# Dedicated buffers and an earlier split for the first two FFN up-projection units of each half, with the matching reordering on the scalar, GpSimd, tensor and sync queues

A Trainium2 kernel in raw Bass, reviewed for correctness before it was run.

## The reference

~~~python
import math
import jax, jax.numpy as jnp
from jax import lax
import numpy as np
D_MODEL = 1024
BATCH = 1
SEQ = 1024
DEPTH = 1
CHUNK = 64
D_MIX = D_MODEL
W_GROUP = D_MIX // 4
GMLP_GROUPS = 4
GMLP_DG = W_GROUP // GMLP_GROUPS
GMLP_CHUNK = 128
DSA_HEADS = 4
DSA_HEAD_DIM = W_GROUP // DSA_HEADS
IDX_HEADS = 8
IDX_DIM = 32
DSA_TOPK = 256
DSA_QBLK = 128
POOL_GROUPS = 4
POOL_DG = W_GROUP // POOL_GROUPS
POOL_WINDOWS = (2, 4, 8, 16)
SWA_HEADS = 4
SWA_KV_HEADS = 2
SWA_HEAD_DIM = W_GROUP // SWA_HEADS
SWA_WINDOW = 128
REL_BUCKETS = 32
REL_MAX_DIST = 1024
D_FF = 2816
CONV_WIDTH = 3
EPS = 1e-6
NEG_INF = -1e30
IN_WIDTHS = (2 * W_GROUP,
             W_GROUP, W_GROUP, W_GROUP,
             IDX_HEADS * IDX_DIM, IDX_DIM, IDX_HEADS,
             W_GROUP,
             W_GROUP,
             SWA_KV_HEADS * SWA_HEAD_DIM,
             SWA_KV_HEADS * SWA_HEAD_DIM)
N_IN = (2 * W_GROUP + 3 * W_GROUP + IDX_HEADS * IDX_DIM + IDX_DIM + IDX_HEADS
        + W_GROUP + W_GROUP + 2 * SWA_KV_HEADS * SWA_HEAD_DIM)
kernel_name = "hybrid_parallel_mixer_streaming_encoder"
def _rms(x):
    xf = x.astype(jnp.float32)
    return (xf * lax.rsqrt(jnp.mean(xf * xf, axis=-1, keepdims=True) + EPS)).astype(x.dtype)
def rms_norm(x, g):
    return _rms(x) * g
def rel_bucket(rel):
    nb = REL_BUCKETS // 2
    max_exact = nb // 2
    ret = jnp.where(rel > 0, nb, 0)
    n = jnp.abs(rel)
    nf = jnp.maximum(n, 1).astype(jnp.float32)
    large = max_exact + (jnp.log(nf / max_exact) / math.log(REL_MAX_DIST / max_exact)
                         * (nb - max_exact)).astype(jnp.int32)
    large = jnp.minimum(large, nb - 1)
    return ret + jnp.where(n < max_exact, n, large)
def gmlp_mixer(z, ws, bs):
    bsz, seq = z.shape[:2]
    z = jax.nn.gelu(z)
    u, vv = z[..., :W_GROUP], z[..., W_GROUP:]
    vf = vv.reshape(bsz, seq, GMLP_GROUPS, GMLP_DG).astype(jnp.float32)
    mu = vf.mean(-1, keepdims=True)
    var = jnp.mean((vf - mu) ** 2, axis=-1, keepdims=True)
    vn = ((vf - mu) * lax.rsqrt(var + EPS)).astype(z.dtype)
    vn = vn.reshape(bsz, seq // GMLP_CHUNK, GMLP_CHUNK, GMLP_GROUPS, GMLP_DG)
    pos_chunk = jnp.arange(GMLP_CHUNK) // CHUNK
    mask = pos_chunk[:, None] >= pos_chunk[None, :]
    s = jnp.einsum('gij,bnjgd->bnigd', jnp.where(mask, ws, 0), vn) + bs.T[:, :, None]
    return u * s.reshape(bsz, seq, W_GROUP)
def dsa_mixer(q, k, v, qi, ki, wi, rel_tab):
    bsz, seq = q.shape[:2]
    topk = min(DSA_TOPK, seq // 4)
    nblk = seq // DSA_QBLK
    key_chunk = jnp.arange(seq) // CHUNK
    def to_blocks(a):
        return jnp.moveaxis(a.reshape(bsz, nblk, DSA_QBLK, *a.shape[2:]), 1, 0)
    def one_block(args):
        qi_b, wi_b, q_b, blk = args
        qpos = blk * DSA_QBLK + jnp.arange(DSA_QBLK)
        qchunk = qpos // CHUNK
        admissible = key_chunk[None, :] <= qchunk[:, None]
        dots = jnp.einsum('bqhd,bsd->bqhs', qi_b, ki).astype(jnp.float32) * (IDX_DIM ** -0.5)
        score = jnp.einsum('bqh,bqhs->bqs', wi_b.astype(jnp.float32) * (IDX_HEADS ** -0.5),
                           jax.nn.relu(dots))
        score = jnp.where(admissible[None], score, -jnp.inf)
        _, idx = lax.top_k(score, topk)
        valid = (idx // CHUNK) <= qchunk[None, :, None]
        k_sel = jax.vmap(lambda a, i: a[i])(k, idx)
        v_sel = jax.vmap(lambda a, i: a[i])(v, idx)
        bias = rel_tab[rel_bucket(idx - qpos[None, :, None])]
        logits = (jnp.einsum('bqhd,bqkhd->bqhk', q_b, k_sel).astype(jnp.float32)
                  * (DSA_HEAD_DIM ** -0.5) + jnp.moveaxis(bias, -1, 2).astype(jnp.float32))
        logits = jnp.where(valid[:, :, None, :], logits, NEG_INF)
        p = jax.nn.softmax(logits, axis=-1)
        return jnp.einsum('bqhk,bqkhd->bqhd', p.astype(v.dtype), v_sel)
    outs = lax.map(one_block, (to_blocks(qi), to_blocks(wi), to_blocks(q), jnp.arange(nblk)))
    return jnp.moveaxis(outs, 0, 1).reshape(bsz, seq, DSA_HEADS * DSA_HEAD_DIM)
def pool_mixer(z, w, scale):
    bsz, seq = z.shape[:2]
    zf = z.astype(jnp.float32)
    cs = jnp.cumsum(zf, axis=1)
    count = jnp.arange(1, seq + 1, dtype=jnp.float32)[:, None]
    outs = []
    for g, win in enumerate(POOL_WINDOWS):
        sl = slice(g * POOL_DG, (g + 1) * POOL_DG)
        c_g = cs[..., sl]
        lower = jnp.pad(c_g, ((0, 0), (win, 0), (0, 0)))[:, :seq]
        outs.append((c_g - lower) / jnp.minimum(count, win) - zf[..., sl])
    pooled = jnp.concatenate(outs, axis=-1).astype(z.dtype).reshape(bsz, seq, POOL_GROUPS, POOL_DG)
    y = jnp.einsum('bsgc,gcd->bsgd', pooled, w).reshape(bsz, seq, W_GROUP)
    return y * scale
def _shift_chunks(a, s):
    if s == 0:
        return a
    pad = [(0, 0)] * a.ndim
    pad[1] = (s, 0)
    return jnp.pad(a, pad)[:, :a.shape[1]]
def swa_mixer(q, k, v, sinks, rel_tab):
    bsz, seq = q.shape[:2]
    nc = seq // CHUNK
    nband = SWA_WINDOW // CHUNK
    gq = SWA_HEADS // SWA_KV_HEADS
    qc = q.reshape(bsz, nc, CHUNK, SWA_KV_HEADS, gq, SWA_HEAD_DIM)
    kc = k.reshape(bsz, nc, CHUNK, SWA_KV_HEADS, SWA_HEAD_DIM)
    vc = v.reshape(bsz, nc, CHUNK, SWA_KV_HEADS, SWA_HEAD_DIM)
    kb = jnp.concatenate([_shift_chunks(kc, s) for s in range(nband - 1, -1, -1)], axis=2)
    vb = jnp.concatenate([_shift_chunks(vc, s) for s in range(nband - 1, -1, -1)], axis=2)
    i = jnp.arange(CHUNK)[:, None]
    j = jnp.arange(nband * CHUNK)[None, :]
    rel = j - (nband - 1) * CHUNK - i
    bias = jnp.moveaxis(rel_tab[rel_bucket(rel)], -1, 0).reshape(
        SWA_KV_HEADS, gq, CHUNK, nband * CHUNK).astype(jnp.float32)
    logits = (jnp.einsum('bnqkgd,bnjkd->bnkgqj', qc, kb).astype(jnp.float32)
              * (SWA_HEAD_DIM ** -0.5) + bias)
    key_chunk = jnp.arange(nc)[:, None] - (nband - 1) + (jnp.arange(nband * CHUNK) // CHUNK)[None, :]
    logits = jnp.where((key_chunk >= 0)[None, :, None, None, None, :], logits, NEG_INF)
    sink = sinks.astype(jnp.float32).reshape(SWA_KV_HEADS, gq)[:, :, None, None]
    m = jnp.maximum(logits.max(-1, keepdims=True), sink)
    e = jnp.exp(logits - m)
    p = e / (e.sum(-1, keepdims=True) + jnp.exp(sink - m))
    out = jnp.einsum('bnkgqj,bnjkd->bnqkgd', p.astype(v.dtype), vb)
    return out.reshape(bsz, seq, SWA_HEADS * SWA_HEAD_DIM)
def conv_glu(h, w_up, conv_w, conv_b, w_down):
    a, gate = jnp.split(h @ w_up, 2, axis=-1)
    a = lax.conv_general_dilated(a, conv_w[:, None, :], window_strides=(1,),
                                 padding=((CONV_WIDTH - 1, 0),),
                                 dimension_numbers=('NWC', 'WIO', 'NWC'),
                                 feature_group_count=D_FF) + conv_b
    return (jax.nn.gelu(a) * gate) @ w_down
def setup_inputs(seed: int = 0) -> dict:
    key = jax.random.key(seed)
    ks = jax.random.split(key, 20)
    def nrm(k, shape, s):
        return jax.random.normal(k, shape, jnp.float32) * s
    return {
        "x": nrm(ks[0], (BATCH, SEQ, D_MODEL), 1.0),
        "c": nrm(ks[1], (BATCH, D_MODEL), 1.0),
        "w_ada": nrm(ks[2], (DEPTH, D_MODEL, 6 * D_MODEL), 0.5 * D_MODEL ** -0.5),
        "b_ada": nrm(ks[3], (DEPTH, 6 * D_MODEL), 0.01),
        "norm1_g": 1.0 + nrm(ks[4], (DEPTH, D_MODEL), 0.02),
        "norm2_g": 1.0 + nrm(ks[5], (DEPTH, D_MODEL), 0.02),
        "w_in": nrm(ks[6], (DEPTH, D_MODEL, N_IN), D_MODEL ** -0.5),
        "gmlp_ws": nrm(ks[7], (DEPTH, GMLP_GROUPS, GMLP_CHUNK, GMLP_CHUNK), GMLP_CHUNK ** -0.5),
        "gmlp_bs": 1.0 + nrm(ks[8], (DEPTH, GMLP_GROUPS, GMLP_CHUNK), 0.02),
        "pool_w": nrm(ks[9], (DEPTH, POOL_GROUPS, POOL_DG, POOL_DG), POOL_DG ** -0.5),
        "pool_scale": 0.5 + nrm(ks[10], (DEPTH, W_GROUP), 0.1),
        "swa_sinks": nrm(ks[11], (DEPTH, SWA_HEADS), 0.5),
        "rel_bias": nrm(ks[12], (REL_BUCKETS, DSA_HEADS + SWA_HEADS), 0.5),
        "mix_out_g": 1.0 + nrm(ks[13], (DEPTH, D_MIX), 0.02),
        "w_out": nrm(ks[14], (DEPTH, D_MIX, D_MODEL), D_MIX ** -0.5),
        "ffn_w_up": nrm(ks[15], (DEPTH, D_MODEL, 2 * D_FF), D_MODEL ** -0.5),
        "ffn_conv_w": nrm(ks[16], (DEPTH, CONV_WIDTH, D_FF), CONV_WIDTH ** -0.5),
        "ffn_conv_b": nrm(ks[17], (DEPTH, D_FF), 0.01),
        "ffn_w_down": nrm(ks[18], (DEPTH, D_FF, D_MODEL), D_FF ** -0.5),
        "final_g": 1.0 + nrm(ks[19], (D_MODEL,), 0.02),
    }
def reference(x, c, w_ada, b_ada, norm1_g, norm2_g, w_in, gmlp_ws, gmlp_bs, pool_w, pool_scale,
              swa_sinks, rel_bias, mix_out_g, w_out, ffn_w_up, ffn_conv_w, ffn_conv_b, ffn_w_down,
              final_g):
    bsz, seq, _ = x.shape
    offs = np.cumsum(IN_WIDTHS)[:-1].tolist()
    cond = jax.nn.silu(c)
    for l in range(DEPTH):
        mod = cond @ w_ada[l] + b_ada[l]
        sh1, sc1, g1, sh2, sc2, g2 = [m[:, None, :] for m in jnp.split(mod, 6, axis=-1)]
        h = rms_norm(x, norm1_g[l]) * (1.0 + sc1) + sh1
        z = h @ w_in[l]
        za, zq, zk, zv, zqi, zki, zwi, zc, zdq, zdk, zdv = jnp.split(z, offs, axis=-1)
        ya = gmlp_mixer(za, gmlp_ws[l], gmlp_bs[l])
        yb = dsa_mixer(zq.reshape(bsz, seq, DSA_HEADS, DSA_HEAD_DIM),
                       zk.reshape(bsz, seq, DSA_HEADS, DSA_HEAD_DIM),
                       zv.reshape(bsz, seq, DSA_HEADS, DSA_HEAD_DIM),
                       zqi.reshape(bsz, seq, IDX_HEADS, IDX_DIM), zki, zwi,
                       rel_bias[:, :DSA_HEADS])
        yc = pool_mixer(zc, pool_w[l], pool_scale[l])
        yd = swa_mixer(zdq.reshape(bsz, seq, SWA_HEADS, SWA_HEAD_DIM),
                       zdk.reshape(bsz, seq, SWA_KV_HEADS, SWA_HEAD_DIM),
                       zdv.reshape(bsz, seq, SWA_KV_HEADS, SWA_HEAD_DIM),
                       swa_sinks[l], rel_bias[:, DSA_HEADS:])
        y = _rms(jnp.stack([ya, yb, yc, yd], axis=2)).reshape(bsz, seq, D_MIX) * mix_out_g[l]
        x = x + g1 * (y @ w_out[l])
        h = rms_norm(x, norm2_g[l]) * (1.0 + sc2) + sh2
        x = x + g2 * conv_glu(h, ffn_w_up[l], ffn_conv_w[l], ffn_conv_b[l], ffn_w_down[l])
    return rms_norm(x, final_g)
_drawn_inputs = setup_inputs
def setup_inputs(seed=0):
    import zlib
    import numpy as np
    out = dict(_drawn_inputs(seed))
    spreads = {}
    factors = {'b_ada': 3.544,
     'norm1_g': 5.956,
     'norm2_g': 8.0,
     'gmlp_bs': 8.0,
     'swa_sinks': 8.0,
     'mix_out_g': 8.0,
     'ffn_conv_b': 8.0,
     'final_g': 2.83}
    for name, (base, spread) in spreads.items():
        noise = np.random.default_rng([zlib.crc32(name.encode()), seed]).standard_normal(out[name].shape)
        drawn = base * np.exp(spread * noise) if base else spread * noise
        out[name] = __import__('jax').numpy.asarray(drawn.astype(out[name].dtype))
    for name, factor in factors.items():
        out[name] = (out[name] * factor).astype(out[name].dtype)
    return out
~~~

## The kernel before

This version passed the check below.

Parts that the change does not touch are left out, as marked.

~~~python
from contextlib import ExitStack
import numpy as np
import concourse.bass as bass
from concourse import mybir
F32 = mybir.dt.float32
F32R = mybir.dt.float32r
F16 = mybir.dt.float16
I32 = mybir.dt.int32
U8 = mybir.dt.uint8
ALU = mybir.AluOpType
ACT = mybir.ActivationFunctionType
AX = mybir.AxisListType.X
P = 128
D = 1024
S = 1024
KD = D // P
NBLK = S // P
HALF = 512
HB = HALF // P
W = 256
DFF = 2816
NF = DFF // P
GROUPS = (8, 8, 6)
EPS = 1e-6
NEG = -1e30
IDX_HEADS, IDX_DIM = 8, 32
HEADS, HD = 4, 64
TOPK = 256
ROUNDS = TOPK // 8
DROP_BLOCK = 2
DROP_ROUNDS = (3 * P - TOPK) // 8
NO_KEY = -3.0e38
TAKEN = -3.4e38
TAKEN_BELOW = -3.2e38
U_QI, U_KIWI, U_Q, U_K, U_V, U_C, U_DQ, U_DK, U_DV, U_A = 0, 2, 3, 5, 7, 9, 11, 13, 14, 15
N_IN = 19
N_OUT = KD
N_FFN = 2 * NF + len(GROUPS) * KD
N_HALF = N_OUT + N_FFN
N_UNITS = N_IN + N_HALF
WI_COL = 32
TOP_BLOCKS = range(2, NBLK)
LATE_BLOCKS = range(HB, NBLK)
SEARCHES = (range(4, 6), range(6, 8))
SEARCH_STEPS = 35
BASE = 16512
# ... lines 47 to 55 left out
def build(nc, a, out):
    with ExitStack() as ctx:
        def at(name, shape, offset):
            return nc.alloc_sbuf_tensor_at(name, shape, F32, offset=BASE + offset)
        def sem(name):
            return ctx.enter_context(nc.semaphore(name))
        RA, RB, RC, RD, RE, RG, RH = 0, 65536, 98304, 131072, 155648, 163840, 180736
        RM = RH + 24576
# ... lines 64 to 102 left out
        za_t = at("za_t", [P, 4, S], RC)
        kiwi = at("kiwi", [P, S], RC)
        stage = [at("stage_0", [P, S], RC + 24704), at("stage_1", [P, S], RC + 4096),
                 at("stage_2", [P, S], RC + 8192)]
        zc = [at("zc_0", [P, 16 + S], RC + 16384), at("zc_1", [P, 16 + S], RC + 20544)]
        y = at("y", [P, NBLK, D], RC)
        logit_late = at("logit_late", [P, 3, S], RC)
        qk_f = at("qk_f", [P, S], RD)
        qk_hi = at("qk_hi", [P, S], RD + 4096)
        qk_lo = at("qk_lo", [P, S], RD + 8192)
        k_st = at("k_st", [P, HEADS, S], RD)
        v = at("v", [P, NBLK, W], RD + 16384)
        w_ada0 = at("w_ada0", [P, 2, 2, D], RD)
        w_first = [at(f"w_first_{i}", [P, 2, KD, P], o) for i, o in enumerate((RD + 16384, RD + 24576, RG))]
        qi_lo = at("qi_lo", [P, 2, S], RD + 16384)
        w_ada1 = at("w_ada1", [P, 2, D], RE)
        pool_w = at("pool_w", [P, 2, P], RE)
        bias_m = at("bias_m", [P, 2, S], RE)
        bias_e = at("bias_e", [P, 2, HALF], RE)
        p_t = at("p_t", [P, 2, HB, P], RE + 4096)
        diag_y = at("diag_y", [P, 4, HB, P], RB + 4096)
        gmlp_junk = at("gmlp_junk", [P, HB, W], RB + 12288)
        sum2 = at("sum2", [P, HALF], RB + 28672)
        onehot = at("onehot", [32, S + P], RG)
        fbias = at("fbias", [HEADS * 2, S + P], RG + 4608)
        SC, n_sc = score_columns()
        score = at("score", [P, n_sc], RG)
        flags = nc.alloc_sbuf_tensor_at("flags", [P, S], F16, offset=BASE + RG)
        unread_of = [nc.alloc_sbuf_tensor_at(f"unread_{i}", [P, 2, S], U8, offset=BASE + o)
                     for i, o in enumerate((RC + 28800, RG))]
        junk_late = nc.alloc_sbuf_tensor_at("junk_late", [P, 4, W], U8, offset=BASE + RG + 2048)
# ... lines 134 to 184 left out
        ps = ctx.enter_context(nc.psum_tensor("ps", [P, 8, 512], F32))
# ... lines 186 to 189 left out
        f_dram = nc.dram_tensor("f_dram", (8, S + P), F32, kind="Internal")
        bias_rows = bass.AP(tensor=f_dram, offset=0, ap=[[1, P], [S + P, HEADS], [1, HALF]])
        qi_dram = nc.dram_tensor("qi_dram", (2, IDX_HEADS, IDX_DIM, S), F32, kind="Internal")
        qk_dram = nc.dram_tensor("qk_dram", (2, 2 * HEADS, HD, S), F32, kind="Internal")
# ... lines 194 to 312 left out
        DOTS = dot_chunks()
# ... lines 314 to 327 left out
        N_SEQ = N_IN + 2 * N_HALF
        N_FIRST = 4
        DOT_UNIT = 5
        DOT_STEPS = len(DOTS) // IDX_HEADS
        FIN_BANKS = (4, 0)
        FIRST_LATE = HEADS * HB
        U_POOL = 14
        GATE_BANKS = (2, 3, 6, 7)
        Y_BANKS = ((6, 7, 2, 3, 4, 5, 0, 1), (6, 7, 0, 1, 6, 7, 0, 1))
        Y_GROUPS = (0, 2, 3, 1)
        Y_ORDER = tuple(2 * m + i for m in Y_GROUPS for i in range(2))
        PAIRS = 2 * HB
        BEHIND = 2
        ADA_UNIT = 3
        EARLY = [b for b in TOP_BLOCKS if b not in LATE_BLOCKS]
        TOP_STEPS = N_IN - DOT_UNIT
# ... lines 344 to 353 left out
        def q_place(b):
            return 2 * (b // HB) + b % 2
        def sq_bank(h, g):
            return 4 if (h, g) == (0, 2) else 0
        def late_chunk(I, c):
            return FIRST_LATE + 2 * (I - FIRST_LATE) + c
        def load_queries(queue, b):
            for part in range(2):
                for j in range(2):
                    queue.dma_start(q_st[q_place(b)][HD * j:HD * j + HD, part],
                                  qk_dram.ap()[part, 0:HEADS].rearrange("h d s -> d h s")[:, :, P * b:P * b + P]
                                  ).then_inc(q_loaded[b % 2], 16)
        def raw_ready(n):
            return w_loaded[n % 2], 16 * (n // 2 + 1)
        block = ctx.enter_context(nc.Block())
        @block.sync
        def _(sp):
# ... lines 371 to 380 left out
            def load(n):
                if n >= 2:
                    sp.wait_ge(w_lo_ready, n - 1)
                sp.dma_start(w_raw[:, n % 2], w[n]).then_inc(w_loaded[n % 2], 16)
            wa = a["w_ada"].rearrange("(c p) d -> p c d", p=P)
            def load_ada(i):
# ... lines 387 to 408 left out
            load(5)
            sp.wait_ge(unit_done, 2)
            for n in range(ADA_UNIT, N_IN):
                if n >= N_FIRST:
                    load(n + 2)
                for c in (16 + 2 * (n - ADA_UNIT), 17 + 2 * (n - ADA_UNIT)):
                    if c >= 18:
                        sp.wait_ge(ada_rest_summed, c - 17)
                    sp.dma_start(w_ada1[:, c % 2], wa[:, c]).then_inc(ada_w_rest[c % 2], 16)
            sp.wait_ge(unit_done, N_IN)
            sp.wait_ge(bias_row_stored, 16)
            sp.dma_start(swa_bias[:], bass.AP(tensor=f_dram, offset=HEADS * (S + P), ap=[[1, P], [S + P, HEADS], [1, 2 * P]])).then_inc(swa_table_loaded, 16)
# ... lines 421 to 424 left out
            for b in range(2):
                sp.wait_ge(dsa_logits_ready, HEADS * (b + 1))
                load_queries(sp, b + 2)
            def loads(first, count, h):
                with sp.Fori(0, count // 2, 1) as i:
                    for j in range(2):
                        sp.wait_ge(w_lo_ready, first + j - 1 + 2 * i)
                        sp.dma_start(w_raw[:, (first + j) % 2], w[first - N_HALF * h + j + 2 * i]
                                     ).then_inc(w_loaded[(first + j) % 2], 16)
            def bias_slice(I):
                b, hd = I // HEADS, I % HEADS
                sp.dma_start(bias_m[:, I % 2, 0:P * (b + 1)],
                             bass.AP(tensor=f_dram, offset=hd * (S + P), ap=[[1, P], [1, P * (b + 1)]])
                             ).then_inc(bias_slice_loaded[I % 2], 16)
            (_, _, nu1, _, _), (_, nf2, nu2, nd2, _) = group_bases(0)[1:]
            loads(N_IN + 2, nu1 - N_IN, 0)
            sp.wait_ge(y_turned, KD)
            load_queries(sp, HB)
            sp.wait_ge(dsa_biased, FIRST_LATE)
            for I in range(FIRST_LATE, FIRST_LATE + 2):
                bias_slice(I)
            loads(nu1 + 2, nu2 - nu1, 0)
            sp.wait_ge(unit_done, nu2)
            load_queries(sp, HB + 1)
            for k in range(2 * nf2 + KD):
                if nu2 + k + 2 < nd2 + KD:
                    load(nu2 + k + 2)
                if 1 <= k < 15:
                    sp.wait_ge(dsa_biased, FIRST_LATE + k)
                    bias_slice(FIRST_LATE + k + 1)
                if k == 5:
                    sp.wait_ge(dsa_logits_ready, FIRST_LATE + HEADS)
                    load_queries(sp, HB + 2)
                if k == 9:
                    sp.wait_ge(dsa_logits_ready, FIRST_LATE + 2 * HEADS)
                    sp.wait_ge(q_loaded[1], 64 * 3)
                    load_queries(sp, HB + 3)
# ... lines 462 to 465 left out
            for n in range(N_SEQ, N_SEQ + 2):
                sp.wait_ge(w_lo_ready, n - 1)
                sp.dma_start(w_raw[:, n % 2], w[0]).then_inc(w_loaded[n % 2], 16)
        @block.gpsimd
        def _(pool):
            def w_lo_unit(slot, ready, i=None):
                pool.wait_ge(w_hi_ready, ready)
                pool.tensor_tensor(r(w_lo[:, slot]), w_raw[:, slot], w_hi[:, slot],
                                   ALU.subtract).then_inc(w_lo_ready, 1)
            def lo(n):
                hi_t, lo_t = w_of(n)
                pool.wait_ge(w_hi_ready, n + 1)
                pool.tensor_tensor(r(lo_t), w_raw[:, n % 2], hi_t, ALU.subtract).then_inc(w_lo_ready, 1)
            def plink(ins):
                link(pool, pool_chain, ins)
            def doubled(src, win, dst, row):
                plink(pool.tensor_tensor(dst[row:P, 2 * win - 1:], src[row:P, 2 * win - 1:],
                                         src[row:P, win - 1:16 + S - win], ALU.add))
            def pool_out(tile, row, sums):
                rows = slice(row, row + 64)
                plink(pool.tensor_tensor(sums[rows, 16:32], sums[rows, 16:32], pool_c[rows, tile], ALU.mult))
# ... lines 487 to 493 left out
            pool.wait_ge(consts_set, 3)
            pool.wait_ge(w_lo_ready, N_FIRST)
            pool.memset(ws_t[64:128, :, 0:64], 0.0).then_inc(consts_set, 1)
            pool.wait_ge(consts_set, 4)
# ... lines 498 to 503 left out
            def query_key_lo(n):
                pool.wait_ge(qk_hi_ready, n - U_Q + 1)
                if n > U_Q:
                    pool.wait_ge(qk_stored, 32 * (n - U_Q))
                pool.tensor_tensor(qk_lo[:], qk_f[:], qk_hi[:], ALU.subtract).then_inc(qk_lo_ready, 1)
            ada_products(ADA_UNIT)
            query_key_lo(U_Q)
            for n in range(N_FIRST, N_IN):
                if n == U_C:
                    pool.wait_ge(norm_lo, N1)
                    pool.memset(zc[0][:, 0:16], 0.0).then_inc(pool_padded, 1)
                    pool.memset(zc[1][:, 0:16], 0.0).then_inc(pool_padded, 1)
# ... lines 516 to 519 left out
                if n >= U_POOL:
                    pool.wait_ge(w_lo_ready, n + 2)
                if n == U_POOL:
                    pool.wait_ge(unit_out, U_C + 2)
# ... lines 524 to 546 left out
            def masked_bias(I):
                b, hd = I // HEADS, I % HEADS
                if I >= 10:
                    pool.wait_ge(dsa_biased, I - 1)
                pool.tensor_tensor(bias_e[:, I % 2, 0:P * (b + 1)], backwards(bias_0[:, hd, 0:P * (b + 1)]),
                                   score[:, SC[b]:SC[b] + P * (b + 1)], ALU.add).then_inc(bias_and_mask, 1)
# ... lines 553 to 564 left out
                                         gm[:, b, W:].rearrange("p (g c) -> p g c", c=64),
                                         st3[:, 4 * b:4 * b + 4].unsqueeze(2).to_broadcast([P, 4, 64]), ALU.subtract))
                pool.tensor_tensor(gm_sq[:, b % 2], vn[:, b], vn[:, b], ALU.mult).then_inc(ln_centred, 1)
            for h in range(2):
                nb = half_base(h)
                def pairs(base, count):
                    with pool.Fori(0, count, 1) as i:
                        for j in (2, 3):
                            w_lo_unit((base + j) % 2, base + j + 1 + 2 * i)
                if h == 0:
                    lo(N_IN + 1)
                    tables_ready(0)
                    pool.wait_ge(pool_done, 2)
                    for I in range(HEADS * 2, FIRST_LATE):
                        masked_bias(I)
                pairs(nb, N_OUT // 2)
                for g, nf, nu, nd, f0 in group_bases(h):
                    F = 2 + NF * h + f0
                    if (h, g) == (0, 2):
                        late_masked_bias(FIRST_LATE)
                        for f in range(nf):
                            for j in range(2):
                                late_masked_bias(FIRST_LATE + 2 * f + j + 1)
                                n = nu + 2 * f + j + 2
                                w_lo_unit(n % 2, n + 1)
                            pool.wait_ge(act_hi_ready, F + f + 1)
                            pool.tensor_tensor(r(act_lo[:, f]), act_f[:, f % 2], act_hi[:, f], ALU.subtract).then_inc(act_lo_ready, 1)
                        for k in range(KD):
                            if 2 * nf + k + 1 < FIRST_LATE:
                                late_masked_bias(FIRST_LATE + 2 * nf + k + 1)
                            w_lo_unit((nd + k + 2) % 2, nd + k + 3)
                        continue
                    with pool.Fori(0, nf // 2, 1) as i:
                        for u in range(2):
# ... lines 599 to 601 left out
                            pool.tensor_tensor(r(act_lo[:, u + 2 * i]), act_f[:, u], act_hi[:, u + 2 * i],
                                               ALU.subtract).then_inc(act_lo_ready, 1)
                    pairs(nd, KD // 2)
        @block.scalar
        def _(act):
            def split_hi(slot, ready_sem, ready, used):
                act.wait_ge(ready_sem, ready)
                if used is not None:
                    act.wait_ge(unit_done, used)
                act.activation(r(w_hi[:, slot]), w_raw[:, slot], ACT.Copy).then_inc(w_hi_ready, 1)
            def hi(n):
                rs, rv = raw_ready(n)
                act.wait_ge(rs, rv)
                if n > N_FIRST:
                    act.wait_ge(unit_done, n - 1)
                act.activation(r(w_of(n)[0]), w_raw[:, n % 2], ACT.Copy).then_inc(w_hi_ready, 1)
            def hi_in(n, i, step=2):
                rs, rv = raw_ready(n)
                split_hi(n % 2, rs, rv + 8 * step * i, n - 1 + step * i)
            act.wait_ge(c_loaded, 16)
            act.activation(cond[:], cond[:], ACT.Silu).then_inc(cond_ready, 1)
            for n in range(KD):
# ... lines 624 to 626 left out
                act.activation(sq_x[:, n % 2], x_sb[:, n], ACT.Square, scale=D ** -0.5).then_inc(squares_ready, 1)
            def root(m, bank, blocks=HB):
                act.wait_ge(mean_square, m + 1)
                act.activation(root_s[:, 0:blocks], ps[:, bank, 0:blocks], ACT.Sqrt, bias=eps[:]).then_inc(root_ready, 1)
            root(0, 4, NBLK)
            hi(0)
            hi(1)
            act.wait_ge(rms_spread, 1)
            act.activation(rms_x[:], ps[:, 4:6].rearrange("p b c -> p (b c)"), ACT.Copy).then_inc(rms_kept, 1)
            def split_tiles(t0, n0, count, tmp, hi_t, bias):
                for g in range(count):
                    act.wait_ge(norm_scaled, t0 + g + 1)
# ... lines 639 to 649 left out
            def relus(quad):
# ... lines 651 to 656 left out
                if b + 2 < NBLK and DOTS[i + 1][0] != b:
                    stack_queries(b + 2)
            def pool_scale(row, sums, win):
                rows = slice(row, row + 64)
                act.activation(sums[rows, 32:], sums[rows, 32:], ACT.Copy, scale=1.0 / win).then_inc(pool_scaled, 1)
            def v_evac(g):
                act.wait_ge(v_turned, g + 1)
                col, blk = g // 2, HB * (g % 2)
                dst = v[:, blk:blk + HB, P * col:P * col + P] if col < 2 else dv[:, blk:blk + HB]
                act.activation(dst, ps[:, 4 + g % 3].rearrange("p (b c) -> p b c", b=HB), ACT.Copy).then_inc(v_out, 1)
            def stack_queries(b):
                for j, part in enumerate((0, 1, 0)):
# ... lines 669 to 671 left out
            def evac(n):
                act.wait_ge(unit_done, n + 1)
                src = ps[:, bank_of(n):bank_of(n) + 2].rearrange("p b c -> p (b c)")
                f = ACT.Copy
# ... lines 676 to 789 left out
            for h in range(2):
                nb = half_base(h)
                def exps(i):
                    b = i // 2
                    for e in range(2):
                        hd = 2 * (i % 2) + e
                        I = HEADS * b + hd
# ... lines 797 to 800 left out
                def probs_back(i, e):
# ... lines 802 to 805 left out
                    act.activation(p_t[:, e, 0:b + 1], ps[:, 1].rearrange("p (h c) -> p h c", h=4)[:, 0:b + 1],
                                   ACT.Copy).then_inc(dsa_probs, 1)
                squared = 12 * h
                def y_squares(b, groups, unread_):
# ... lines 810 to 816 left out
                def late_squares(b):
                    act.wait_ge(dsa_out_ready, b + 1)
                    y_squares(b, range(4), junk_late)
                def y_roots(cols, done):
                    act.wait_ge(y_squares_ready, done)
                    act.activation(y_root[:, cols], y_sum[:, cols], ACT.Sqrt, bias=eps[:], scale=1.0 / W).then_inc(y_root_ready, 1)
                def scale_late_rows(positions):
                    act.wait_ge(y_inverted, 2)
                    for m_ in positions:
# ... lines 826 to 829 left out
                        ins.then_inc(y_scaled_act, 1)
                def result(hh, g):
                    act.wait_ge(final_ready, KD * hh + g + 1)
                    act.dma_start(out.rearrange("(k p) s -> p k s", p=P)[:, g, HALF * hh:HALF * hh + HALF],
                                  fin_o[:, g]).then_inc(out_stored, 16)
# ... lines 835 to 840 left out
                def late_probs(I):
                    for c in range(2):
# ... lines 843 to 846 left out
                        act.activation(p_late[:, c, 0:m], ps[:, 6].rearrange("p (h c) -> p h c", h=4)[:, 0:m],
                                       ACT.Copy).then_inc(dsa_probs, 1)
                def swa_pool_squares(b):
                    act.wait_ge(swa_out_ready, b + 1)
# ... lines 851 to 892 left out
                for i, g in enumerate(Y_ORDER):
                    act.wait_ge(y_turned, KD * h + i + 1)
                    act.activation(r(y_hi[:, g]), ps[:, Y_BANKS[h][i]], ACT.Copy, scale=mix_g[:, g:g + 1]).then_inc(norm_hi, 1)
                def square(g, j, J, q, bank):
                    act.wait_ge(squares_added, q - 1)
                    act.wait_ge(residual_added, J + 3)
                    act.activation(ps[:, bank + j], x2_of[h][:, g], ACT.Square, scale=D ** -0.5).then_inc(squares_ready, 1)
                def column_loop(base, J, q0, bank):
                    with act.Fori(0, KD // 2, 1) as i:
                        for j in range(2):
                            hi_in(base + 2 + j, i)
                            if q0:
                                square(j + 2 * i, j, J + j + 2 * i, q0 + j + 2 * i, bank)
                def split_unit(n):
                    rs, rv = raw_ready(n)
                    split_hi(n % 2, rs, rv, n - 1)
                J = 4 * KD * h
                if h == 0:
                    column_loop(nb, J, s0 - KD, sq_bank(0, None))
                else:
                    root(2, FIN_BANKS[0])
                    for g in range(KD):
                        split_unit(nb + 2 + g)
                        square(g, g % 2, J + g, s0 - KD + g, sq_bank(1, None))
                        result(0, g)
                root(1 + 2 * h, 6)
                split_tiles(N1 + KD * h, n0 + KD, KD, h2_t_of[h], lambda g: h2_hi[:, g],
                            lambda g: mod[:, 3 * KD + g:3 * KD + g + 1])
                if h == 1:
                    act.wait_ge(out_stored, 16 * KD)
                def conv_input(f, row, u):
                    act.wait_ge(conv_done, f - 1)
                    act.activation(conv_in[:, u, 0:2], halo[:, row], ACT.Copy).then_inc(halo_in, 1)
                    act.wait_ge(halo_in, f + 1)
                    act.activation(conv_in[:, u, 2:], ps[:, u], ACT.Copy)
                    act.activation(halo[:, row], ps[:, u, HALF - 2:], ACT.Copy).then_inc(halo_out, 1)
                    act.wait_ge(halo_out, f + 1)
                    act.activation(ps[:, u], ps[:, u], ACT.Identity, bias=conv_w[:, row, 3:4],
                                   scale=conv_w[:, row, 2:3]).then_inc(conv_in_ready, 1)
                def gelu(f, u):
                    act.wait_ge(conv_done, f + 1)
                    act.wait_ge(act_ready, f - 1)
                    act.activation(conv_t[:, u], ps[:, u], ACT.Gelu_apprx_tanh).then_inc(gelu_ready, 1)
                def act_split(f, tile, u):
                    act.wait_ge(act_ready, f + 1)
                    act.activation(r(act_hi[:, tile]), act_f[:, u], ACT.Copy).then_inc(act_hi_ready, 1)
                for g, nf, nu, nd, f0 in group_bases(h):
                    F = 2 + NF * h + f0
                    if (h, g) == (0, 2):
                        for f in range(nf):
                            I = FIRST_LATE + 2 * f
# ... lines 944 to 955 left out
                        for k in range(KD):
                            I = FIRST_LATE + 2 * nf + k
                            if 0 < k < 6:
                                late_probs(I - 2)
                            if k < 4:
                                late_exp(I)
                            if k == 6:
                                late_squares(NBLK - 1)
                                y_roots(slice(0, 16), 28)
                            if k == 7:
                                scale_late_rows((2, 3))
                            split_unit(nd + k + 2)
                            square(k, k % 2, J + 8 + 8 * g + k, s0 + k, sq_bank(0, 2))
                            if k == 3:
                                late_squares(NBLK - 2)
                        continue
                    with act.Fori(0, nf // 2, 1) as i:
                        for u in range(2):
                            f = F + u + 2 * i
                            hi_in(nu + 2 + 2 * u, i, 4)
                            conv_input(f, f0 + u + 2 * i, u)
                            gelu(f, u)
                            hi_in(nu + 3 + 2 * u, i, 4)
                            act_split(f, u + 2 * i, u)
                    column_loop(nd, J + 8 + 8 * g, s0 if g == 2 else 0, sq_bank(h, g))
            root(4, FIN_BANKS[1])
            for g in range(KD):
                result(1, g)
            act.wait_ge(out_stored, 16 * 2 * KD)
        @block.vector
        def _(dve):
            def vlink(ins):
                link(dve, dve_chain, ins)
            def add_squares(n0, count, ring, acc):
                for n in range(n0, n0 + count):
                    dve.wait_ge(squares_ready, n + 1)
# ... lines 992 to 1007 left out
            def scaled(i):
                if i >= 2:
                    dve.wait_ge(norm_lo, i - 1)
                    dve.wait_ge(norm_hi, i - 1)
                dve.scalar_tensor_tensor(out=h_t[:, i % 2], in0=x_sb[:, i], scalar=scale_g[:, 0, i:i + 1], in1=rms_x[:],
                                         op0=ALU.mult, op1=ALU.mult).then_inc(norm_scaled, 1)
            def rest(i):
                dve.wait_ge(norm_hi, i + 1)
                dve.scalar_tensor_tensor(out=r(h_lo[:, i]), in0=h_t[:, i % 2], scalar=mod[:, i:i + 1], in1=h_hi[:, i],
                                         op0=ALU.add, op1=ALU.subtract).then_inc(norm_lo, 1)
            vlink(dve.memset(sum_x[:], 0.0))
            add_squares(0, 2, sq_x, sum_x[:])
# ... lines 1020 to 1043 left out
            dve.wait_ge(params_loaded, 16 * 8)
            def split_tiles(t0, n0, count, make, tmp, lo_t, shift):
                if n0:
                    dve.wait_ge(norm_lo, n0)
                make(0).then_inc(norm_scaled, 1)
                for g in range(count):
                    if g + 1 < count:
                        if g >= 1:
                            dve.wait_ge(norm_lo, n0 + g)
                        make(g + 1).then_inc(norm_scaled, 1)
                    dve.wait_ge(norm_hi, n0 + g + 1)
                    lo_, hi_ = lo_t(g)
                    dve.scalar_tensor_tensor(out=r(lo_), in0=tmp[:, g % 2], scalar=shift(g), in1=hi_,
                                             op0=ALU.add, op1=ALU.subtract).then_inc(norm_lo, 1)
            for n in range(2):
                dve.wait_ge(unit_out, n + 1)
                dve.tensor_tensor(r(qi_lo[:, n]), ps[:, 2 * n:2 * n + 2].rearrange("p b c -> p (b c)"), qi_hi[:, n],
                                  ALU.subtract).then_inc(qi_lo_ready, 1)
            dve.wait_ge(unit_out, U_KIWI + 1)
            dve.tensor_tensor(r(ki_st[2 * IDX_DIM:]), ps[0:IDX_DIM, bank_of(U_KIWI):bank_of(U_KIWI) + 2].rearrange("p b c -> p (b c)"),
                              ki_st[0:IDX_DIM], ALU.subtract).then_inc(ki_lo_ready, 1)
            dve.wait_ge(wi_turned, 1)
            for cols, scale in ((slice(0, 1), -IDX_HEADS ** -0.5), (slice(1, 6), IDX_HEADS ** -0.5)):
# ... lines 1067 to 1260 left out
            for h in range(2):
                nb = half_base(h)
                x2 = x2_of[h]
                def soft(i):
# ... lines 1265 to 1270 left out
                    for e in range(2):
                        hd = 2 * (i % 2) + e
                        I = HEADS * b + hd
# ... lines 1274 to 1285 left out
                    for e in range(2):
                        hd = 2 * (i % 2) + e
                        I = HEADS * b + hd
# ... lines 1289 to 1450 left out
                for g, nf, nu, nd, f0 in group_bases(h):
                    F = 2 + NF * h + f0
# ... lines 1453 to 1464 left out
                    for f in range(nf):
                        I = FIRST_LATE + 2 * f
# ... lines 1467 to 1485 left out
        def _(pe):
# ... lines 1487 to 1653 left out
            for h in range(2):
                def logits(i):
                    b, t = i // 2, i % 2
                    I = HEADS * b + 2 * t
# ... lines 1658 to 1667 left out
                def turn(i, e):
                    I = 2 * i + e
# ... lines 1670 to 1718 left out
                for i, g in enumerate(Y_ORDER):
                    if h == 0 and i == 0:
                        pe.wait_ge(gmlp_out, 4)
                    if h == 0 and i == 4:
                        pe.wait_ge(dsa_biased, FIRST_LATE)
                    if i == 6 or h == 1:
                        pe.wait_ge(dsa_out_ready, HB * (h + 1))
# ... lines 1726 to 1733 left out
                    if h == 1 and i >= 4:
                        pe.wait_ge(norm_lo, n0 + i - 3)
                    for t in range(4):
                        at_, rows = ps[:, Y_BANKS[h][i], P * t:P * t + P], y[:, HB * h + t, P * g:P * g + P]
# ... lines 1738 to 1741 left out
                    tr.then_inc(y_turned, 1)
                def column_loop(base, J, nk, xh, xl, tiles=None, order=None):
                    with pe.Fori(0, KD // 2, 1) as i:
                        for j in range(2):
# ... lines 1746 to 1748 left out
                J = 4 * KD * h
                if h == 0:
                    pe.wait_ge(norm_lo, n0 + 4)
                    column_loop(nb, J, KD, lambda kk: y_hi[:, kk], lambda kk: y_lo[:, kk],
                                tiles=lambda kk: (norm_lo, n0 + kk + 1), order=Y_ORDER)
# ... lines 1754 to 1762 left out
                def late_logits(I):
                    b, hd = I // HEADS, I % HEADS
                    n = P * (b + 1)
                    pe.wait_ge(dsa_biased, I)
                    if I == FIRST_LATE:
                        pe.wait_ge(residual_added, 2 + 3 * KD)
                    pe.wait_ge(q_loaded[b % 2], 64 * (b // 2 + 1))
                    for c in range(0, n, 512):
                        w_ = min(512, n - c)
                        for part in range(2):
                            mm = pe.matmul(ps[:, 2 + c // 512, 0:w_], r(q_st[q_place(b)][:, part, hd]),
                                           r(k_st[:, hd, c:c + w_]), start=(part == 0), stop=(part == 1))
                    mm.then_inc(dsa_logits_ready, 1)
                def late_turn(I, c):
                    b = I // HEADS
                    pe.wait_ge(dsa_exp, I + 1)
                    pe.wait_ge(dsa_probs, late_chunk(I, c))
                    for t in range(4 * c, min(4 * c + 4, b + 1)):
                        tr = pe.transpose(ps[:, 6, P * (t - 4 * c):P * (t - 4 * c) + P], logit_late[:, I % 3, P * t:P * t + P],
                                          ident[:])
                    tr.then_inc(dsa_turned, 1)
                def late_values(I, c):
                    b, hd = I // HEADS, I % HEADS
                    pe.wait_ge(dsa_probs, late_chunk(I, c) + 1)
                    if hd == 0 and c == 0:
                        pe.wait_ge(dsa_out_ready, b)
                    for t in range(4 * c, min(4 * c + 4, b + 1)):
                        mm = pe.matmul(ps[:, 7, HD * hd:HD * hd + HD], p_late[:, c, t - 4 * c], v[:, t, HD * hd:HD * hd + HD],
                                       start=(t == 0), stop=(t == b))
                    mm.then_inc(late_valued, 1)
                def beside_unit(k, kk):
                    I = FIRST_LATE + k
                    if kk == 0 and k < FIRST_LATE:
                        late_logits(I)
                    if kk == 1 and 3 <= k < FIRST_LATE + 3:
                        late_values(I - 3, 1)
                    if kk == 3 and 2 <= k < FIRST_LATE + 2:
                        late_turn(I - 2, 0)
                    if kk == (5 if k < 12 else 4) and 2 <= k < FIRST_LATE + 2:
                        late_turn(I - 2, 1)
                def after_unit(k):
                    if 2 <= k < FIRST_LATE + 2:
                        late_values(FIRST_LATE + k - 2, 0)
                for g, nf, nu, nd, f0 in group_bases(h):
                    F = 2 + NF * h + f0
                    if (h, g) == (0, 2):
                        for f in range(nf):
                            for j, bank, signal in ((0, f % 2, gelu_ready), (1, 4 + f % 2, act_ready)):
                                k = 2 * f + j
                                gemm((nu + k) % 2, KD, [(bank, lambda kk: h2_hi[:, kk], lambda kk: h2_lo[:, kk])],
                                     nu + k + 1, (signal, F + f - 1), beside=lambda kk: beside_unit(k, kk))
                                after_unit(k)
                        J += KD
                        for g_ in range(KD):
                            k = 2 * nf + g_
                            gemm((nd + g_) % 2, nf, [(g_ % 2, lambda kk: act_hi[:, kk], lambda kk: act_lo[:, kk])],
                                 nd + g_ + 1, (residual_added, J + g_ + 1), *([(gelu_ready, F + 5 + g_)] if g_ < 2 else []),
                                 tiles=(lambda kk: (act_lo_ready, F + kk + 1)) if g_ == 0 else None,
                                 beside=lambda kk: beside_unit(k, kk))
                            after_unit(k)
                        continue
                    with pe.Fori(0, nf // 2, 1) as i:
                        for u in range(2):
                            f = F + u + 2 * i
                            for j, bank, signal in ((0, u, gelu_ready), (1, 4 + u, act_ready)):
                                gemm((nu + j) % 2, KD, [(bank, lambda kk: h2_hi[:, kk], lambda kk: h2_lo[:, kk])],
                                     nu + j + 1 + 2 * u + 4 * i, (signal, f - 1),
                                     tiles=(lambda kk: (norm_lo, n0 + KD + kk + 1)) if (g, u, j) == (0, 0, 0) else None)
                    J += KD
                    column_loop(nd, J, nf, lambda kk: act_hi[:, kk], lambda kk: act_lo[:, kk],
                                tiles=lambda kk: (act_lo_ready, F + kk + 1))
            over_features(4, 5 * KD, FIN_BANKS[1], sum2)
def bias_onehot():
    rel = P - 1 - np.arange(S + P)
    n = np.abs(rel)
    nf = np.maximum(n, 1).astype(np.float32)
    large = 8 + (np.log(nf / np.float32(8)) / np.float32(np.log(1024 / 8)) * np.float32(8)).astype(np.int32)
    bucket = np.where(rel > 0, 16, 0) + np.where(n < 8, n, np.minimum(large, 15))
    return (np.arange(32)[:, None] == bucket[None, :]).astype(np.float32)
def pool_counts():
    t = np.arange(1, 17, dtype=np.float32)
    rows = [1 / np.minimum(t, np.float32(w)) for w in (2, 4, 8, 16)]
    c = np.stack([np.stack([rows[0], rows[2]]), np.stack([rows[1], rows[3]])])
# ... lines 1846 to 1852 left out
def weight_units(w_in, w_out, w_up, w_down):
# ... lines 1854 to 1858 left out
    def unit(m):
        return m.reshape(-1, P, P).transpose(1, 0, 2)
    def tiles(x0, n):
        return [cols((x0 + P * i, x0 + P * i + P)) for i in range(n)]
    zc, zdq = 1576, 1832
# ... lines 1864 to 1879 left out
def kernel(x, c, w_ada, b_ada, norm1_g, norm2_g, w_in, gmlp_ws, gmlp_bs, pool_w, pool_scale,
# ... lines 1881 to 1909 left out
    ins = {n: nc.dram_tensor(f"in_{n}", v.shape, F32, kind="ExternalInput").ap() for n, v in arrays.items()}
    out = nc.dram_tensor("out", (D, S), F32, kind="ExternalOutput").ap()
# ... lines 1912 to 1915 left out
~~~

## The change

The first two up-projection units of each half get their own high and low tiles, `up_hi` and `up_lo`, in memory that is dead by then. They can therefore be split while the output projection still holds both `w_hi`/`w_lo` slots, and the next two units can follow into those slots early. The tensor engine then runs both first units together, tile by tile, as the second norm delivers `h2`. The late bias slices are loaded later because one of the new tiles shares their memory.

~~~diff
--- before.py
+++ after.py
@@ -114,8 +114,10 @@
         v = at("v", [P, NBLK, W], RD + 16384)
         w_ada0 = at("w_ada0", [P, 2, 2, D], RD)
         w_first = [at(f"w_first_{i}", [P, 2, KD, P], o) for i, o in enumerate((RD + 16384, RD + 24576, RG))]
         qi_lo = at("qi_lo", [P, 2, S], RD + 16384)
+        up_hi = at("up_hi", [P, 2, KD, P], RC)
+        up_lo = [at("up_lo_0", [P, KD, P], RC + 8192), at("up_lo_1", [P, KD, P], RE)]
         w_ada1 = at("w_ada1", [P, 2, D], RE)
         pool_w = at("pool_w", [P, 2, P], RE)
         bias_m = at("bias_m", [P, 2, S], RE)
         bias_e = at("bias_e", [P, 2, HALF], RE)
@@ -439,12 +441,11 @@
             (_, _, nu1, _, _), (_, nf2, nu2, nd2, _) = group_bases(0)[1:]
             loads(N_IN + 2, nu1 - N_IN, 0)
             sp.wait_ge(y_turned, KD)
             load_queries(sp, HB)
-            sp.wait_ge(dsa_biased, FIRST_LATE)
+            loads(nu1 + 2, nu2 - nu1, 0)
             for I in range(FIRST_LATE, FIRST_LATE + 2):
                 bias_slice(I)
-            loads(nu1 + 2, nu2 - nu1, 0)
             sp.wait_ge(unit_done, nu2)
             load_queries(sp, HB + 1)
             for k in range(2 * nf2 + KD):
                 if nu2 + k + 2 < nd2 + KD:
@@ -576,9 +577,13 @@
                     tables_ready(0)
                     pool.wait_ge(pool_done, 2)
                     for I in range(HEADS * 2, FIRST_LATE):
                         masked_bias(I)
-                pairs(nb, N_OUT // 2)
+                pairs(nb, N_OUT // 2 - 1)
+                for j in range(2):
+                    n = nb + N_OUT + j
+                    pool.wait_ge(w_hi_ready, n + 1)
+                    pool.tensor_tensor(r(up_lo[j][:]), w_raw[:, n % 2], up_hi[:, j], ALU.subtract).then_inc(w_lo_ready, 1)
                 for g, nf, nu, nd, f0 in group_bases(h):
                     F = 2 + NF * h + f0
                     if (h, g) == (0, 2):
                         late_masked_bias(FIRST_LATE)
@@ -905,23 +910,40 @@
                                 square(j + 2 * i, j, J + j + 2 * i, q0 + j + 2 * i, bank)
                 def split_unit(n):
                     rs, rv = raw_ready(n)
                     split_hi(n % 2, rs, rv, n - 1)
+                def split_first_up(j):
+                    n = nb + N_OUT + j
+                    act.wait_ge(*raw_ready(n))
+                    act.activation(r(up_hi[:, j]), w_raw[:, n % 2], ACT.Copy).then_inc(w_hi_ready, 1)
                 J = 4 * KD * h
+                bank = sq_bank(h, None)
                 if h == 0:
-                    column_loop(nb, J, s0 - KD, sq_bank(0, None))
+                    with act.Fori(0, KD // 2 - 1, 1) as i:
+                        for j in range(2):
+                            hi_in(nb + 2 + j, i)
+                            square(j + 2 * i, j, J + j + 2 * i, s0 - KD + j + 2 * i, bank)
                 else:
                     root(2, FIN_BANKS[0])
-                    for g in range(KD):
+                    for g in range(KD - 2):
                         split_unit(nb + 2 + g)
-                        square(g, g % 2, J + g, s0 - KD + g, sq_bank(1, None))
+                        square(g, g % 2, J + g, s0 - KD + g, bank)
+                        result(0, g)
+                split_first_up(0)
+                split_first_up(1)
+                for g in range(KD - 2, KD):
+                    square(g, g % 2, J + g, s0 - KD + g, bank)
+                    split_unit(nb + N_OUT + 2 + g - KD + 2)
+                    if h == 1:
                         result(0, g)
                 root(1 + 2 * h, 6)
                 split_tiles(N1 + KD * h, n0 + KD, KD, h2_t_of[h], lambda g: h2_hi[:, g],
                             lambda g: mod[:, 3 * KD + g:3 * KD + g + 1])
                 if h == 1:
                     act.wait_ge(out_stored, 16 * KD)
-                def conv_input(f, row, u):
+                def conv_input(f, row, u, done=None):
+                    if done:
+                        act.wait_ge(unit_done, done)
                     act.wait_ge(conv_done, f - 1)
                     act.activation(conv_in[:, u, 0:2], halo[:, row], ACT.Copy).then_inc(halo_in, 1)
                     act.wait_ge(halo_in, f + 1)
                     act.activation(conv_in[:, u, 2:], ps[:, u], ACT.Copy)
@@ -968,9 +990,18 @@
                             square(k, k % 2, J + 8 + 8 * g + k, s0 + k, sq_bank(0, 2))
                             if k == 3:
                                 late_squares(NBLK - 2)
                         continue
-                    with act.Fori(0, nf // 2, 1) as i:
+                    if g == 0:
+                        conv_input(F, f0, 0, nu + 1)
+                        gelu(F, 0)
+                        act_split(F, 0, 0)
+                        split_unit(nu + 4)
+                        conv_input(F + 1, f0 + 1, 1)
+                        gelu(F + 1, 1)
+                        split_unit(nu + 5)
+                        act_split(F + 1, 1, 1)
+                    with act.Fori(1 if g == 0 else 0, nf // 2, 1) as i:
                         for u in range(2):
                             f = F + u + 2 * i
                             hi_in(nu + 2 + 2 * u, i, 4)
                             conv_input(f, f0 + u + 2 * i, u)
@@ -1789,8 +1820,21 @@
                     for t in range(4 * c, min(4 * c + 4, b + 1)):
                         mm = pe.matmul(ps[:, 7, HD * hd:HD * hd + HD], p_late[:, c, t - 4 * c], v[:, t, HD * hd:HD * hd + HD],
                                        start=(t == 0), stop=(t == b))
                     mm.then_inc(late_valued, 1)
+                def first_up(nu, F):
+                    pe.wait_ge(w_lo_ready, nu + 2)
+                    pe.wait_ge(act_ready, F - 1)
+                    if h == 1:
+                        pe.wait_ge(final_ready, KD)
+                    for kk in range(KD):
+                        pe.wait_ge(norm_lo, n0 + KD + kk + 1)
+                        for j, bank in enumerate((0, 4)):
+                            pe.matmul(ps[:, bank], r(up_hi[:, j, kk]), r(h2_hi[:, kk]), start=(kk == 0), stop=False)
+                            pe.matmul(ps[:, bank], r(up_hi[:, j, kk]), r(h2_lo[:, kk]), start=False, stop=False)
+                            mm = pe.matmul(ps[:, bank], r(up_lo[j][:, kk]), r(h2_hi[:, kk]), start=False, stop=(kk == KD - 1))
+                            if kk == KD - 1:
+                                mm.then_inc(unit_done, 1)
                 def beside_unit(k, kk):
                     I = FIRST_LATE + k
                     if kk == 0 and k < FIRST_LATE:
                         late_logits(I)
@@ -1820,15 +1864,19 @@
                                  tiles=(lambda kk: (act_lo_ready, F + kk + 1)) if g_ == 0 else None,
                                  beside=lambda kk: beside_unit(k, kk))
                             after_unit(k)
                         continue
-                    with pe.Fori(0, nf // 2, 1) as i:
+                    if g == 0:
+                        first_up(nu, F)
+                        for j, bank, signal in ((0, 1, gelu_ready), (1, 5, act_ready)):
+                            gemm((nu + j) % 2, KD, [(bank, lambda kk: h2_hi[:, kk], lambda kk: h2_lo[:, kk])],
+                                 nu + j + 3, (signal, F))
+                    with pe.Fori(1 if g == 0 else 0, nf // 2, 1) as i:
                         for u in range(2):
                             f = F + u + 2 * i
                             for j, bank, signal in ((0, u, gelu_ready), (1, 4 + u, act_ready)):
                                 gemm((nu + j) % 2, KD, [(bank, lambda kk: h2_hi[:, kk], lambda kk: h2_lo[:, kk])],
-                                     nu + j + 1 + 2 * u + 4 * i, (signal, f - 1),
-                                     tiles=(lambda kk: (norm_lo, n0 + KD + kk + 1)) if (g, u, j) == (0, 0, 0) else None)
+                                     nu + j + 1 + 2 * u + 4 * i, (signal, f - 1))
                     J += KD
                     column_loop(nd, J, nf, lambda kk: act_hi[:, kk], lambda kk: act_lo[:, kk],
                                 tiles=lambda kk: (act_lo_ready, F + kk + 1))
             over_features(4, 5 * KD, FIN_BANKS[1], sum2)
~~~

## The check

The check is the build for the chip, then a run in the instruction-level simulator with its race detector on. The run must end, and the outputs must be finite and agree with the reference within bounds. The ways it can end:

A. it passes
B. a data race: two accesses to the same memory (SBUF, PSUM or DRAM) that nothing orders, a PSUM bank conflict among them
C. a semaphore race: a wait that different increments can meet, or an increment or clear that is not ordered with a wait and can change what the wait sees
D. deadlock or hang: instructions wait on each other for ever, whether the build finds the cycle, the simulator stops, or the run times out
E. NaN or inf turns up in an output or on the way
F. wrong values: finite, but they differ from the reference by more than the check allows
G. a read of memory that was never written or still holds another tile's data, or an access out of bounds
H. the build refuses the kernel: no space, an operand or instruction that the hardware rules do not allow, or a check of the builder such as low-precision accumulation
I. the chip stops the program with an error

## The review, before the run

**Unit numbers.** For h = 0, `nb` = 19. The output projection is units 19..26, and group 0 starts at `nu` = 27. `unit_done` has no offset: `evac(n)` waits for `n + 1`, and `sp.wait_ge(unit_done, N_IN)` stands for nineteen finished units.

**Scalar queue, the riskiest place.**
- The loop now runs three trips. It splits units 21..26 and takes squares 0..5.
- `split_first_up(0)` and `(1)` split units 27 and 28 into `up_hi`, waiting only for the raw load.
- The tail loop over g = 6, 7 then does `square(g, ...)` and `split_unit(nb + N_OUT + 2 + g - KD + 2)`.
- For g = 6 the unit is 19 + 8 + 2 + 6 − 8 + 2 = 29. `split_unit` is unchanged and ends in `split_hi(n % 2, rs, rv, n - 1)`, so the scalar engine waits for `unit_done >= 28`. That means unit 27 has finished.

**Who can finish unit 27.**
- Unit 27 is the first unit of `first_up`. Its increment sits on the kk = 7 matmul, behind `pe.wait_ge(norm_lo, n0 + KD + kk + 1)` for all eight tiles.
- Those `norm_lo` counts come from the vector engine, which first waits for `norm_hi`.
- `norm_hi` comes from the scalar engine's `split_tiles(N1 + KD * h, ...)`. That call, and `root(1 + 2 * h, 6)` before it, stand after the tail loop in the scalar program.
- `square(7)` also comes after the blocked wait, so the norm's mean square lacks its eighth tile.
- The tensor engine's column loop brings `unit_done` to 27, one short of 28. Scalar waits for tensor, tensor for vector, and vector for scalar.

The slot rule `n - 1` assumes that unit n−2 held the same `w_hi` slot. Units 27 and 28 no longer use the slots, so slot 29 % 2 was last held by unit 25. `unit_done >= 26`, which is n − 3, would suffice. The old order split unit 29 inside the FFN loop, after `split_tiles`, where `n - 1` could be met. Half 1 has the same shape.

**Checked and found safe.**
- `up_hi` and `up_lo[0]` fill RC to RC+12288, which is `y` blocks 0..2. The scalar engine has waited for every `y_turned` of the half before it writes. GpSimd follows through `w_hi_ready`.
- `logit_late` shares those bytes but is used only in group (0, 2), after `first_up` of half 0 and before half 1.
- `up_lo[1]` shares RE with `bias_e` and `bias_m` slot 0. The dropped `dsa_biased` wait on sync is covered, because `y_turned >= KD` follows the tensor engine's own wait for it.
- The bias slices now follow `loads(nu1 + 2, ...)`, whose last wait is `w_lo_ready >= nu2`. That lies well after `first_up`'s reads.
- GpSimd counts match: `pairs(nb, 3)` covers nb+2..nb+7, then two explicit splits cover nb+8 and nb+9.
- Raw loads do not block: unit 29's load needs unit 27's low part, which is made without `unit_done`.
- In `first_up`, banks 0 and 4 each get one `start` and one `stop`. Interleaving groups in different banks does not disturb the accumulation state. `final_ready >= KD` guards bank 4 in half 1.
- The next two gemms use `nu + j + 3` and `(signal, F)`, which match f = F+1. Both peeled Fori loops start at 1 consistently.
- Shapes and dtypes of the new tiles match `w_raw[:, n % 2]`.

Allocations in the omitted lines could also alias RC. The h2 tiles are not written before the blocked wait, so a race on them would come too late.

The least trusted place is the `split_unit` call in the g = 6, 7 loop. The Trainium skill, "Debugging Trainium Hangs", lists an unsatisfiable set of semaphore waits as a cause of hangs, and this is one.

Chances: A 2%, B 2%, C 1%, D 92%, E 0.5%, F 1%, G 0.5%, H 1%, I 0%.

Forecast: D.

## The result

The version deadlocked.

~~~text
DeadlockException: Deadlock detected!
simulate(): machine quiescent with 31 timeline(s) still parked — deadlock:
  core 0 I-10104: parked on SemWait { wait: SyncWait { sync_type: semaphore, id: 143, ant_name: Some("w_lo_ready"), wait_mode: sem_ge_reg, wait_value: None, wait_reg: Some("SP_tmp_353") }, receive_overhead_ns: 0 }
  core 0 I-1978: parked on SemWait { wait: SyncWait { sync_type: semaphore, id: 144, ant_name: Some("unit_done"), wait_mode: sem_ge_imm, wait_value: Some(28), wait_reg: None }, receive_overhead_ns: 8 }
  core 0 I-1980: parked on DeviceAcquire { device: Engine { engine: Activation, component: WAIT_STAGE }, role: OTHER, parts: DeviceParts { mask: 65535, mode: 0 } }
  core 0 I-4440: parked on SemWait { wait: SyncWait { sync_type: semaphore, id: 129, ant_name: Some("squares_ready"), wait_mode: sem_ge_imm, wait_value: Some(16), wait_reg: None }, receive_overhead_ns: 11 }
  core 0 I-7666: parked on DeviceAcquire { device: Engine { engine: PE, component: WAIT_STAGE }, role: OTHER, parts: DeviceParts { mask: 65535, mode: 0 } }
  core 0 I-7666: parked on SemWait { wait: SyncWait { sync_type: semaphore, id: 130, ant_name: Some("squares_added"), wait_mode: sem_ge_imm, wait_value: Some(16), wait_reg: None }, receive_overhead_ns: 29 }
  core 0 I-7667: parked on DeviceAcquire { device: Engine { engine: PE, component: WAIT_STAGE }, role: OTHER, parts: DeviceParts { mask: 65535, mode: 0 } }
  core 0 I-7668: parked on DeviceAcquire { device: Engine { engine: PE, component: WAIT_STAGE }, role: OTHER, parts: DeviceParts { mask: 65535, mode: 0 } }
  core 0 I-7669: parked on DeviceAcquire { device: Engine { engine: PE, component: WAIT_STAGE }, role: OTHER, parts: DeviceParts { mask: 65535, mode: 0 } }
  core 0 I-7671: parked on DeviceAcquire { device: Engine { engine: PE, component: WAIT_STAGE }, role: OTHER, parts: DeviceParts { mask: 65535, mode: 0 } }
  core 0 I-7672: parked on DeviceAcquire { device: Engine { engine: PE, component: WAIT_STAGE }, role: OTHER, parts: DeviceParts { mask: 65535, mode: 0 } }
  core 0 I-7673: parked on DeviceAcquire { device: Engine { engine: PE, component: WAIT_STAGE }, role: OTHER, parts: DeviceParts { mask: 65535, mode: 0 } }
  core 0 I-7674: parked on DeviceAcquire { device: Engine { engine: PE, component: WAIT_STAGE }, role: OTHER, parts: DeviceParts { mask: 65535, mode: 0 } }
  core 0 I-779: parked on SemWait { wait: SyncWait { sync_type: semaphore, id: 142, ant_name: Some("w_hi_ready"), wait_mode: sem_ge_reg, wait_value: None, wait_reg: Some("Pool_tmp_776") }, receive_overhead_ns: 35 }
[cut]
~~~

## The repair

A later version passed the same check. Against the failing version:

~~~diff
--- before.py
+++ after.py
@@ -926,19 +926,20 @@
                     root(2, FIN_BANKS[0])
                     for g in range(KD - 2):
                         split_unit(nb + 2 + g)
                         square(g, g % 2, J + g, s0 - KD + g, bank)
                         result(0, g)
                 split_first_up(0)
                 split_first_up(1)
                 for g in range(KD - 2, KD):
                     square(g, g % 2, J + g, s0 - KD + g, bank)
-                    split_unit(nb + N_OUT + 2 + g - KD + 2)
+                    n = nb + N_OUT + 2 + g - (KD - 2)
+                    split_hi(n % 2, *raw_ready(n), n - 3)
                     if h == 1:
                         result(0, g)
                 root(1 + 2 * h, 6)
                 split_tiles(N1 + KD * h, n0 + KD, KD, h2_t_of[h], lambda g: h2_hi[:, g],
                             lambda g: mod[:, 3 * KD + g:3 * KD + g + 1])
                 if h == 1:
                     act.wait_ge(out_stored, 16 * KD)
                 def conv_input(f, row, u, done=None):
                     if done:
~~~

## Why

**The lines.** The tail loop of the scalar program holds the fault:

`square(g, g % 2, J + g, s0 - KD + g, bank)`
`split_unit(nb + N_OUT + 2 + g - KD + 2)`

For h = 0, `nb` is 19, so g = 6 gives unit 19 + 8 + 2 + 6 − 8 + 2 = 29. `split_unit` ends in `split_hi(n % 2, rs, rv, n - 1)`, which is a wait for `unit_done >= 28`. `unit_done` counts finished units from zero, so 28 means that unit 27 is finished. Unit 27 is the first of the two that `first_up` computes.

**Code order.**
- Scalar: square 6, split of unit 29 (waits here), square 7, split of unit 30, `root`, `split_tiles`.
- Vector: adds the squares one by one, each behind a wait on `squares_ready`.
- Tensor: `column_loop` for units 19 to 26, then the mean square, then `first_up`, whose last matmuls raise `unit_done` to 28 and 29.

**The circle.** The output projection brings `unit_done` to 27.
1. Scalar waits for 28, so it never issues square 7.
2. Eight squares of `x` and eight of this half make sixteen. Square 7 is the sixteenth, and a timeline is parked on `squares_ready` with value 16.
3. The sixteenth square is therefore never added. I-7666, which is also listed on the PE wait stage, is parked on `squares_added` with value 16, and later tensor instructions queue behind it.
4. The tensor engine stands before `first_up`, so unit 27 never finishes.

I-1978 is the scalar's wait: `unit_done`, immediate 28. `conv_input(F, f0, 0, nu + 1)` also waits for 28 in half 0, but it comes later on the same queue, behind the tail loop's wait for the same count. The stop is therefore in the tail loop.

The register waits of sync on `w_lo_ready` and of GpSimd on `w_hi_ready` fit the missing unit 29. They would be consequences, not links of the circle.

**Why the number was wrong.** `n - 1` protects a slot whose last user was unit n − 2. Units 27 and 28 now live in `up_hi` and `up_lo`, so slot 29 % 2 was last used by unit 25, and slot 30 % 2 by unit 26.

**The repair.** The deciding line is `split_hi(n % 2, *raw_ready(n), n - 3)`. For unit 29 it waits for 26, which means unit 25 is finished; for unit 30 it waits for 27, which means unit 26 is finished. The column loop supplies both without the norm.

This is a cure, since the wait still covers the last reader of the slot, and the version passed the check. The line `n = nb + N_OUT + 2 + g - (KD - 2)` only respells the same unit number; it changes no value.

**Not settled.** The semaphore and register values at the stop are not printed. The tensor line that waits for `squares_added` and the vector call that adds this half's squares are in parts left out, so the first's place before `first_up` and the second's form are inferred from the message. Half 1 was not reached in the failing run; it uses the same formula.

## On a chip

It would hang on a chip as well: by the code, the circle consists of ordinary semaphore waits on in-order work, and no checker rule takes part. The Trainium skill, "Debugging Trainium Hangs", names an unsatisfiable set of semaphore waits as a cause of hangs; no run on a chip is shown.

## The review in hindsight

The forecast was right, and so was the line. The deciding step was to work out the unit number and ask who could raise the count: "For g = 6 the unit is 19 + 8 + 2 + 6 − 8 + 2 = 29", followed by the question of who finishes unit 27. The observation that slot 29 % 2 was last held by unit 25, and that n − 3 would suffice, is what the repair does.

The circle it put first, through `norm_lo` and `split_tiles`, is a true dependence of unit 27 and would hold the scalar engine even with square 7 issued. The run stopped on a shorter one: as the message is read above, the tensor engine had not reached `first_up` but stood at `squares_added` 16. The review had that link too, "`square(7)` also comes after the blocked wait", but only as an addition. The tensor line that makes this link the first to bite is in a part left out.

It also did not mention that `conv_input(F, f0, 0, nu + 1)` carries the same threshold of 28, which matters when reading the message.

## What to carry to other kernels

When some units of a rotating two-slot buffer move to memory of their own, recompute every release count that was written as a fixed distance: the last user of the slot may no longer be two units back. When a wait moves earlier in an engine's program, list what that engine still has to issue after it, and check that the awaited increment does not depend on any of it. Put the unit numbers in: here 28 against a reachable 27 shows the circle without a run.
